# A change to a kernel

A Trainium2 kernel in Tile. Each change is traced through the code before it is run; then its result is given, and at the end why.

## The inputs

From the reference program:

~~~python
D_MODEL = 2048
BATCH = 1
SEQ = 256
DEPTH = 2
N_EVEN = (DEPTH + 1) // 2
N_ODD = DEPTH // 2
N_MEM = 256
ROPE_THETA = 500000.0
ROT_FRAC = 4
EPS = 1e-6
Q_BLOCK = 128
MLA_HEADS = 8
MLA_Q_RANK = 512
MLA_KV_RANK = 256
MLA_NOPE = 128
MLA_ROPE = 64
MLA_V = 128
MOBA_HEADS = 8
MOBA_DH = 128
MOBA_BLOCK = 256
MOBA_TOPK = 3
MOBA_QCHUNK = 32
SWA_HEADS = 16
SWA_KV_HEADS = 2
SWA_DH = 64
SWA_WINDOW = 128
DIL_HEADS = 6
DIL_DH = 128
DIL_PATTERNS = ((128, 1), (512, 4), (2048, 16))
MEM_HEADS = 4
MEM_DH = 128
MEMQ_W = MEM_HEADS * MEM_DH
EVEN_VW = MLA_HEADS * MLA_V + MOBA_HEADS * MOBA_DH + MEMQ_W
EVEN_SPLITS = (MLA_Q_RANK, MLA_KV_RANK, MLA_ROPE, 3 * MOBA_HEADS * MOBA_DH, MEMQ_W, EVEN_VW)
EVEN_IN = sum(EVEN_SPLITS)
ODD_VW = SWA_HEADS * SWA_DH + DIL_HEADS * DIL_DH + MEMQ_W
ODD_SPLITS = ((SWA_HEADS + 2 * SWA_KV_HEADS) * SWA_DH, 3 * DIL_HEADS * DIL_DH, MEMQ_W, ODD_VW)
ODD_IN = sum(ODD_SPLITS)
kernel_name = "hybrid_mla_moba_swa_dilated_memory"
def setup_inputs(seed: int = 0) -> dict:
    key = jax.random.key(seed)
    ks = jax.random.split(key, 20)
    def dense(k, shape):
        return jax.random.normal(k, shape, jnp.float32) * shape[-2] ** -0.5
    def gain(k, shape):
        return 1.0 + 0.02 * jax.random.normal(k, shape, jnp.float32)
    return {
        "x": jax.random.normal(ks[0], (BATCH, SEQ, D_MODEL), jnp.float32),
        "mem": jax.random.normal(ks[1], (BATCH, N_MEM, D_MODEL), jnp.float32),
        "ev_norm_g": gain(ks[2], (N_EVEN, D_MODEL)),
        "ev_w_in": dense(ks[3], (N_EVEN, D_MODEL, EVEN_IN)),
        "ev_q_norm_g": gain(ks[4], (N_EVEN, MLA_Q_RANK)),
        "ev_w_uq": dense(ks[5], (N_EVEN, MLA_Q_RANK, MLA_HEADS * (MLA_NOPE + MLA_ROPE))),
        "ev_kv_norm_g": gain(ks[6], (N_EVEN, MLA_KV_RANK)),
        "ev_w_ukv": dense(ks[7], (N_EVEN, MLA_KV_RANK, MLA_HEADS * (MLA_NOPE + MLA_V))),
        "ev_mem_norm_g": gain(ks[8], (N_EVEN, D_MODEL)),
        "ev_w_mem_kv": dense(ks[9], (N_EVEN, D_MODEL, 2 * MEMQ_W)),
        "ev_w_out": dense(ks[10], (N_EVEN, EVEN_VW, D_MODEL)),
        "od_norm_g": gain(ks[11], (N_ODD, D_MODEL)),
        "od_w_in": dense(ks[12], (N_ODD, D_MODEL, ODD_IN)),
        "od_sinks": 0.5 * jax.random.normal(ks[13], (N_ODD, SWA_HEADS), jnp.float32),
        "od_mem_norm_g": gain(ks[14], (N_ODD, D_MODEL)),
        "od_w_mem_kv": dense(ks[15], (N_ODD, D_MODEL, 2 * MEMQ_W)),
        "od_w_out": dense(ks[16], (N_ODD, ODD_VW, D_MODEL)),
        "final_norm_g": gain(ks[17], (D_MODEL,)),
    }
def setup_inputs(seed=0):
    import zlib
    import numpy as np
    out = dict(_drawn_inputs(seed))
    spreads = {}
    factors = {'ev_norm_g': 8.0,
     'ev_q_norm_g': 8.0,
     'ev_kv_norm_g': 8.0,
     'ev_mem_norm_g': 8.0,
     'od_norm_g': 8.0,
     'od_sinks': 180.256,
     'od_mem_norm_g': 8.0,
     'final_norm_g': 22.65}
    for name, (base, spread) in spreads.items():
        noise = np.random.default_rng([zlib.crc32(name.encode()), seed]).standard_normal(out[name].shape)
        drawn = base * np.exp(spread * noise) if base else spread * noise
        out[name] = __import__('jax').numpy.asarray(drawn.astype(out[name].dtype))
    for name, factor in factors.items():
        out[name] = (out[name] * factor).astype(out[name].dtype)
    return out
~~~

## The kernel

This version passes the check below. Parts that the changes do not touch are left out, as marked.

~~~python
from collections import deque
from contextlib import ExitStack
import numpy as np
import concourse.bass as bass
import concourse.tile as tile
from concourse import mybir
from concourse._compat import with_exitstack
F32 = mybir.dt.float32
F32R = mybir.dt.float32r
AF = mybir.ActivationFunctionType
OP = mybir.AluOpType
PSUM = bass.MemoryType.PSUM
DRAM = bass.MemoryType.DRAM
S = 256
D = 2048
EPS = 1e-6
NEG = -1e30
HB = 4
RB = 4
AHEAD = HB - 1
NQK = 11
NBIG = 4
NSPL = 4
XIN, XSQ, MSQ = 9, 16, 24
LEAD = 32
WCOLS, BCOL = 1088, 24
def _cols(start, n=128):
    return np.arange(start, start + n)
class Grp:
    def __init__(self, kind, parts, order=None):
        self.kind, self.parts = kind, parts
        if kind == "b":
            if order is None:
                (_, cols, kt, _), = parts
                order = [(0, m, k) for m in range(len(cols)) for k in range(kt)]
            self.order = order
            assert len(order) % 8 == 0
            self.sizes = [1024] * (len(order) // 8)
        else:
            self.mat, self.cols, self.kt, self.rows = parts[0]
            self.nc = len(self.cols)
            self.sizes = [2 * self.nc] * (self.kt // 2)
    def pack(self, mats):
        if self.kind == "a":
            w = mats[self.mat] if self.rows is None else mats[self.mat][self.rows]
            w = w[:, self.cols].reshape(self.kt // 2, 2, 128, self.nc)
            return w.transpose(0, 2, 1, 3).reshape(-1)
        out = np.empty((len(self.order), 128, 128), np.float32)
        for i, (mat, cols, kt, rows) in enumerate(self.parts):
            w = mats[mat] if rows is None else mats[mat][rows]
            w = w[:, np.concatenate(cols)].reshape(kt, 128, len(cols), 128)
            at = [j for j, t in enumerate(self.order) if t[0] == i]
            out[at] = w[[self.order[j][2] for j in at], :, [self.order[j][1] for j in at], :]
        return out.reshape(-1, 8, 128, 128).transpose(0, 2, 1, 3).reshape(-1)
# ... lines 55 to 57 left out
def _gate0(kt):
    return _cols(4416 + kt * 128)
def _rows1():
    r = []
    for k in KORD1:
        if k < 8:
            r.append(np.concatenate([_cols(k * 64, 64), _cols((k + 8) * 64, 64)]))
        else:
            r.append(_cols(k * 128))
    return np.concatenate(r)
def _gate1(kt):
    if kt < 8:
        return 4096 + np.concatenate([_cols(kt * 64, 64), _cols((kt + 8) * 64, 64)])
    return 4096 + _cols(kt * 128)
def _plan():
    p = []
    def add(name, kind, mat, cols, kt, rows=None, order=None):
        p.append((name, Grp(kind, [(mat, cols, kt, rows)], order)))
# ... lines 76 to 135 left out
NLAY = 1280
G_EV, G_EVM, G_OD, G_ODM, G_Q, G_KV = 0, 16, 32, 48, 64, 68
def _consts():
    f = np.float32
    def tab(rot):
        inv = (f(1.0) / (f(500000.0) ** (np.arange(0, rot, 2, dtype=f) / f(rot)))).astype(f)
        ang = (np.arange(S, dtype=f)[:, None] * inv[None, :]).astype(f)
        return np.cos(ang).T.astype(f), np.sin(ang).T.astype(f)
# ... lines 144 to 159 left out
    dist = qi - ki
    def blocks(m):
        return np.concatenate([m[0:128, 0:128], m[128:256, 0:256]], axis=1)
    l0[:, 512:896] = blocks(np.where(dist >= 0, f(0), f(NEG)))
    l1 = c[:, C_LAY + NLAY:]
    c16, s16 = tab(16)
    l1[:, 0:256] = 1.0
    for p in range(128):
        r = p % 64
        if r < 16:
            l1[p, 0:256] = c16[r % 8]
            l1[p, 256:512] = -s16[r % 8] if r < 8 else s16[r % 8]
    l1[:, 512:896] = blocks(np.where((dist >= 0) & (dist <= 127), f(0), f(NEG)))
    cnt = ((dist >= 0) & (dist <= 128)).astype(f) + ((dist >= 0) & (dist % 4 == 0)) \
        + ((dist >= 0) & (dist % 16 == 0))
    ln = np.log(np.maximum(cnt, 1.0).astype(np.float64)) * np.sqrt(128.0)
    l1[:, 896:1280] = blocks(np.where(cnt > 0, ln, NEG).astype(f))
    return c
@with_exitstack
def body(ctx, tc, xr, xT, memT, memr, wall, gains, fing, sinks, consts, out):
    nc = tc.nc
    plan = _plan()
    pers = ctx.enter_context(tc.tile_pool(name="pers", bufs=1))
    wp = ctx.enter_context(tc.tile_pool(name="wp", bufs=1))
    work = ctx.enter_context(tc.tile_pool(name="work", bufs=1))
    small = ctx.enter_context(tc.tile_pool(name="small", bufs=1))
    ps = ctx.enter_context(tc.tile_pool(name="ps", bufs=1, space=PSUM))
    dram = ctx.enter_context(tc.tile_pool(name="dram", bufs=1, space=DRAM))
    ctx.enter_context(tc.manual_schedule())
    class Free:
        def __init__(self, name, n, shape, pool=None, dt=F32):
            self.name = name
            self.free = deque((pool or pers).tile(shape, dt, name=f"{name}{i}") for i in range(n))
            self.low = n
        def get(self):
            assert self.free, f"no {self.name} left"
            t = self.free.popleft()
            self.low = min(self.low, len(self.free))
            return t
        def put(self, t):
            self.free.append(t)
    pers.tile([128, LEAD], F32, name="lead")
    bufA = pers.tile([128, 18, 512], F32R, name="bufA")
    bufB = pers.tile([128, 20, 512], F32R, name="bufB")
    cst = small.tile([128, C_LAY], F32, name="cst")
    lay = small.tile([128, NLAY], F32, name="lay")
    gn = small.tile([128, 70], F32, name="gn")
    snk = small.tile([128, 2, 16], F32, name="snk")
    ones = small.tile([128, 128], F32, name="ones")
    warm = small.tile([128, 2], F32, name="warm")
    mhalf = small.tile([128, 2], F32, name="mhalf")
    Rm = small.tile([128, 256], F32, name="Rm")
    rm = small.tile([128, 2], F32, name="rm")
    kpe = [None, bufA[:, 16, :], bufA[:, 17, :]]
    kc = [None, bufB[:, 16, :]]
    vz = small.tile([128, 2, 128], F32, name="vz")
    vzr = bufB[:, 19, :].rearrange("p (a s c) -> p a s c", a=2, s=2)
    qk = Free("qk", NQK, [128, 256])
    big = Free("big", NBIG, [128, 1024])
    vr = Free("vr", 2, [128, 1024], dt=F32R)
    spl = Free("spl", NSPL, [128, 512], dt=F32R)
    osg = qk
    banks = Free("at", 4, [128, 512], ps)
    ident = cst[:, C_ID:C_ID + 128]
    x1d = dram.tile([4, 128, 1024], F32, name="x1d")
    def wtile(tag, n=256, bufs=2):
        return (small if n < 256 else work).tile([128, n], F32, name=tag, tag=tag, bufs=bufs)
    sizes, offs, kinds = [], [], []
    first = {}
    o = 0
    for name, g in plan:
        first[name] = len(sizes)
        for s in g.sizes:
            sizes.append(s)
            kinds.append(g.kind)
            offs.append(o)
            o += 128 * s
    npieces = len(sizes)
    inserts = {}
    for j in range(4):
# ... lines 240 to 254 left out
    for i in range(npieces):
        stream += inserts.get(i, [])
        if i not in early:
            stream.append(("w", i))
    X, XB = {}, {}
    st8 = {"dma": 0, "use": 0, "inflight": 0}
    raws, splits = {}, {}
    def issue(it):
        if it[0] in "we":
            i = it[1]
            n = sizes[i]
            t = wp.tile([128, 1024], F32, name="raw", tag="raw", bufs=RB)
            src = bass.AP(tensor=wall.tensor, offset=wall.offset + offs[i], ap=[[n, 128], [1, n]])
            nc.sync.dma_start(t[:, :n], src)
            raws[it] = t
        elif it[0] in "mq":
            t = wp.tile([128, 1024], F32, name="raw", tag="raw", bufs=RB)
# ... lines 272 to 274 left out
        elif it[0] == "g":
            for h in range(4):
                t = qk.get()
                GF.append(t)
                nc.sync.dma_start(t, bass.AP(tensor=fing.tensor, offset=fing.offset + 256 * (4 * it[1] + h),
                                             ap=[[0, 128], [1, 256]]))
        elif it[0] == "c":
            nc.sync.dma_start(cst, consts[:, 0:C_LAY])
            nc.sync.dma_start(lay, consts[:, C_LAY:C_LAY + NLAY])
            nc.sync.dma_start(snk[:, 0, :], bass.AP(tensor=sinks.tensor, offset=sinks.offset, ap=[[0, 128], [1, 16]]))
        else:
            t = big.get()
            nc.sync.dma_start(t, (None, xr, x1d)[it[1]][it[2]])
            X[it[1], it[2]] = t.rearrange("p (t c) -> p t c", t=2)
            XB[it[1], it[2]] = t
    def dma_ahead():
        while st8["dma"] < len(stream):
            if st8["dma"] == 1:
                nc.sync.dma_start(gn, gains)
            it = stream[st8["dma"]]
            if it[0] in "wemq":
                if st8["inflight"] == RB:
                    return
                st8["inflight"] += 1
            issue(it)
            st8["dma"] += 1
    later = []
    def consume(it, late=False):
        if it[0] in "we":
# ... lines 304 to 309 left out
            else:
                c = BCOL if kinds[i] == "b" else 0
                hi, lo = (wp.tile([128, WCOLS], F32R, name=h, tag=h, bufs=HB)[:, c:c + 1024] for h in ("hi", "lo"))
            nc.scalar.activation(hi[:, :n], raw[:, :n], AF.Copy)
            splits[i] = (hi, lo)
            def sub():
                nc.vector.tensor_tensor(lo[:, :n], raw[:, :n], hi[:, :n].bitcast(F32), op=OP.subtract)
                st8["inflight"] -= 1
                dma_ahead()
# ... lines 319 to 322 left out
        elif it[0] == "m":
# ... lines 324 to 326 left out
            for k in range(4):
                kt = 4 * j + k
                m = raw[:, 256 * k:256 * (k + 1)]
                g = gn[:, gc + kt:gc + kt + 1]
                nc.scalar.activation(dst[:, kt, 0:256], m, AF.Copy, scale=g)
                nc.vector.scalar_tensor_tensor(dst[:, kt, 256:512], m, g, dst[:, kt, 0:256].bitcast(F32),
                                               op0=OP.mult, op1=OP.subtract)
# ... lines 334 to 341 left out
    GF, nsq = [], [0, 0]
    def ensure(n, late=False):
        n = min(n, npieces)
        while n not in splits and st8["use"] < len(stream) and (n < npieces):
            it = stream[st8["use"]]
            consume(it, late and it == ("w", n))
            st8["use"] += 1
            dma_ahead()
    def sumsq(acc, src, first):
        if first:
            nc.scalar.activation(acc, src, AF.Square)
        else:
            n = src.shape[-1]
            t = wtile("sq", 512, 1)
            nc.scalar.activation(t[:, 0:n], src, AF.Square)
            nc.vector.tensor_tensor(acc, acc, t[:, 0:n], op=OP.add)
    active, queue = [], deque()
    ctl = {"i": 0, "gap": 0, "pace": 5, "max": 4, "heads": 0}
    def launch(g):
        active.append(g)
    def head(g):
        ctl["heads"] += 1
        yield from g
        ctl["heads"] -= 1
    def run_bg():
        ctl["gap"] += 1
        if queue and ctl["heads"] < ctl["max"] and ctl["gap"] >= ctl["pace"]:
            active.append(head(queue.popleft()))
            ctl["gap"] = 0
        for g in list(active):
            try:
                next(g)
            except StopIteration:
                active.remove(g)
    mmring = deque()
    def mmtile():
        if len(mmring) == 4:
            mmring.popleft()["force"]()
        mmring.append({})
        return ps.tile([128, 512], F32, name="mm", tag="mm", bufs=4), mmring[-1]
    def g_evac(slots, evac):
        it = evac()
        left = [1]
        def force():
            if left:
                left.clear()
                for _ in it:
                    pass
        for r in slots:
            r["force"] = force
        yield
        while left:
            try:
                next(it)
# ... lines 396 to 399 left out
    def step(halves):
        i = ctl["i"]
        ensure(i)
        done = []
        halves(*splits[i], 0, done)
        while later:
            later.pop(0)()
        for g in done:
# ... lines 408 to 411 left out
        del splits[i]
        ensure(i + AHEAD, True)
        for g in done:
            launch(g)
        run_bg()
        ctl["i"] = i + 1
    pos = {"g": 0}
    def run(name, xv, evac):
# ... lines 420 to 423 left out
        if g.kind == "b":
# ... lines 425 to 427 left out
            def piece(chunk):
                def mm(hi, lo, half, done):
                    for s, (u, m, kt) in list(enumerate(chunk))[4 * half:4 * half + 4]:
# ... lines 431 to 435 left out
                        c = slice(128 * s, 128 * s + 128)
                        nc.tensor.matmul(p, hi[:, c], x, start=kt == 0, stop=False, skip_group_check=True)
                        nc.tensor.matmul(p[:, 0:256], lo[:, c], x[:, 0:256], start=False,
                                         stop=last, skip_group_check=True)
# ... lines 440 to 444 left out
        else:
            n = g.nc
            def piece(k0):
                def mm(hi, lo, half, done):
# ... lines 449 to 454 left out
                    for t in range(2):
                        p = cur[t][0][:, 0:n]
                        xh = x[:, 128 * t:128 * t + 128]
                        xl = x[:, 256 + 128 * t:256 + 128 * t + 128]
                        nc.tensor.matmul(p, xh, hi[:, w], start=kt == 0, stop=False, skip_group_check=True)
                        nc.tensor.matmul(p, xh, lo[:, w], start=False, stop=False, skip_group_check=True)
                        nc.tensor.matmul(p, xl, hi[:, w], start=False, stop=kt == g.kt - 1,
                                         skip_group_check=True)
                    if kt == g.kt - 1:
                        done.append(g_evac([cur[0][1], cur[1][1]], lambda: evac(0, [cur[0][0], cur[1][0]])))
# ... lines 465 to 467 left out
    def fold(p, o, R=None):
        t = wtile("tmp", bufs=2)
        nc.scalar.activation(t, p[:, 256:512], AF.Copy)
        yield
        nc.vector.tensor_tensor(o, p[:, 0:256], t, op=OP.add)
        if R is not None:
            nc.vector.tensor_tensor(o, o, R, op=OP.mult)
    def split(src, dst):
        hi, lo = (dst[:, 0], dst[:, 1]) if len(dst.shape) == 3 else (dst[:, 0:256], dst[:, 256:512])
        nc.scalar.activation(hi, src, AF.Copy)
        yield
        nc.vector.tensor_tensor(lo, src, hi.bitcast(F32), op=OP.subtract)
    SH16 = [(i + 16) % 32 for i in range(32)]
    SH8 = [i ^ 8 if i < 16 else i for i in range(32)]
    def rope(t, cs, sn, n, mask):
        sw = wtile("rope", bufs=1)
        nc.vector.stream_shuffle(sw[0:n], t[0:n], mask)
        nc.gpsimd.tensor_tensor(t[0:n], t[0:n], cs[0:n], op=OP.mult)
        nc.gpsimd.tensor_tensor(sw[0:n], sw[0:n], sn[0:n], op=OP.mult)
        def add():
            yield
            nc.vector.tensor_tensor(t[0:n], t[0:n], sw[0:n], op=OP.add)
        launch(add())
    def rope32(t):
        rope(t, cst[:, C_R32C:C_R32C + 256], cst[:, C_R32S:C_R32S + 256], 32, SH16)
    def rope_l(t, mask):
        rope(t, lay[:, 0:256], lay[:, 256:512], 128, mask)
    def rsqrt(s, n, r, w=2):
        nc.vector.tensor_scalar(s[:, 0:w], s[:, 0:w], 1.0 / n, EPS, op0=OP.mult, op1=OP.add)
        nc.gpsimd.tensor_tensor(s[:, 2:2 + w], s[:, 0:w], mhalf[:, 0:w], op=OP.pow)
        yield
        nc.vector.tensor_tensor(s[:, 4:4 + w], s[:, 2:2 + w], s[:, 2:2 + w], op=OP.mult)
        nc.vector.tensor_tensor(s[:, 4:4 + w], s[:, 4:4 + w], s[:, 0:w], op=OP.mult)
        nc.vector.tensor_scalar(s[:, 4:4 + w], s[:, 4:4 + w], -0.5, 1.5, op0=OP.mult, op1=OP.add)
        nc.vector.tensor_tensor(r, s[:, 4:4 + w], s[:, 2:2 + w], op=OP.mult)
    def g_bcast(col, pb, R):
        rb = wtile("rb", 256, 1)
        for t in range(2):
            nc.vector.tensor_scalar(rb[:, 128 * t:128 * t + 128], ones, col[:, t:t + 1], None, op0=OP.mult)
        yield
        yield
        yield
        for t in range(2):
            nc.tensor.matmul(pb[:, 128 * t:128 * t + 128], rb[:, 128 * t:128 * t + 128], ident,
                             start=True, stop=True)
        yield
        nc.scalar.activation(R, pb[:, 0:256], AF.Copy)
        banks.put(pb)
    def g_rms(acc, n, R):
        while not banks.free:
            yield
        pc = banks.get()
        for t in range(2):
            for h in range(2):
                nc.tensor.matmul(pc[:, t:t + 1], acc[:, 256 * h + 128 * t:256 * h + 128 * t + 128], ones[:, 0:1],
                                 start=h == 0, stop=h == 1)
        s = wtile("st", 8, 8)
        yield
        nc.vector.tensor_tensor(s[:, 0:2], pc[:, 0:2], rx, op=OP.mult)
        nc.vector.tensor_tensor(s[:, 0:2], s[:, 0:2], rx, op=OP.mult)
        yield from rsqrt(s, n, s[:, 6:8])
        nc.vector.tensor_tensor(s[:, 6:8], s[:, 6:8], rx, op=OP.mult)
        yield from g_bcast(s[:, 6:8], pc, R)
    def g_rows(u, acc, n, col, R):
        while nsq[u] < 4:
            yield
        yield
        yield from g_rstd(acc, col, n)
        yield
        while not banks.free:
            yield
        yield from g_bcast(col, banks.get(), R)
    def scaled_split(t, gcol, R, dst):
        g = gn[:, gcol:gcol + 1]
        nc.gpsimd.tensor_tensor(t, t, R, op=OP.mult)
        yield
        nc.scalar.activation(dst[:, 0:256], t, AF.Copy, scale=g)
        yield
        nc.vector.scalar_tensor_tensor(dst[:, 256:512], t, g, dst[:, 0:256].bitcast(F32),
                                       op0=OP.mult, op1=OP.subtract)
    def rowsq(src, acc):
        nc.scalar.activation(wtile("sq", 512, 1), src, AF.Square, accum_out=acc)
    def g_rstd(ss, r, n):
        s = wtile("st", 8, 8)
        nc.vector.tensor_reduce(s[:, 0:2], ss[:, :, 0:4], axis=mybir.AxisListType.X, op=OP.add)
        yield from rsqrt(s, n, r)
    def g_xnorm(xi, r, dst, flag):
        def quarter(j):
            xn = X.pop((xi, j))
            for t in range(2):
                nc.vector.tensor_scalar(xn[:, t, :], xn[:, t, :], r[:, t:t + 1], None, op0=OP.mult)
            for _ in range(4):
                yield
            while len(banks.free) < 2:
                yield
            bs = [banks.get(), banks.get()]
            for h in range(2):
                for k in range(2):
                    for t in range(2):
                        c = 256 * h + 128 * k
                        nc.tensor.transpose(bs[h][:, 256 * k + 128 * t:256 * k + 128 * t + 128],
                                            xn[:, t, c:c + 128], ident)
            big.put(XB.pop((xi, j)))
            yield
            for h in range(3):
                for k in range(2):
                    kt = 4 * j + 2 * h + k
                    if h < 2:
                        nc.scalar.activation(dst[:, kt, 0:256], bs[h][:, 256 * k:256 * k + 256], AF.Copy,
                                             scale=gn[:, G_OD + kt:G_OD + kt + 1])
                    if h > 0:
                        kt -= 2
                        nc.vector.scalar_tensor_tensor(
                            dst[:, kt, 256:512], bs[h - 1][:, 256 * k:256 * k + 256], gn[:, G_OD + kt:G_OD + kt + 1],
                            dst[:, kt, 0:256].bitcast(F32), op0=OP.mult, op1=OP.subtract)
                        flag.append(kt)
                if h > 0:
                    banks.put(bs[h - 1])
                if h < 2:
                    yield
        for j in range(4):
            launch(quarter(j))
            for _ in range(5):
                yield
    Y, SG, OT = {}, {}, {}
    def put_y(kt, y):
        dst, done = Y["buf"][:, kt, :], Y["done"]
        yield from split(y, dst)
        done.add(kt)
    def g_finish(kt, po):
        if kt in SG:
            sg = SG.pop(kt)
            y = wtile("y", bufs=1)
            nc.vector.tensor_tensor(y, po[:, 0:256], sg, op=OP.mult)
            osg.put(sg)
            banks.put(po)
            yield
            yield from put_y(kt, y)
        else:
            t = osg.get()
            nc.scalar.activation(t, po[:, 0:256], AF.Copy)
            banks.put(po)
            OT[kt] = t
    def g_gate(kt, gf):
        yield
        e = wtile("e", bufs=2)
        nc.scalar.activation(e, gf, AF.Tanh, scale=0.5)
        nc.scalar.activation(e, e, AF.Copy, bias=0.5, scale=0.5)
        yield
        if kt in OT:
            o_ = OT.pop(kt)
            nc.gpsimd.tensor_tensor(gf, gf, o_, op=OP.mult)
            y = wtile("y", bufs=1)
            nc.vector.tensor_tensor(y, gf, e, op=OP.mult)
            osg.put(o_)
            yield
            yield from put_y(kt, y)
        else:
            t = osg.get()
            nc.gpsimd.tensor_tensor(t, gf, e, op=OP.mult)
            SG[kt] = t
    def gate_evac(kts, R=None):
        def evac(m, p):
            gf = wtile("gf", bufs=2)
            yield from fold(p, gf, R)
            launch(g_gate(kts[m], gf))
        return evac
    CUTS3 = (slice(0, 128), slice(128, 384))
    CUTS2 = (slice(0, 256), slice(256, 512))
    def g_softmax(sc, cuts, mask, scale, sink, out):
        P = wtile("P", 512, 4)
        s = wtile("st", 8, 8)
        out.append(P)
        if mask is None:
            nc.vector.tensor_reduce(s[:, 0:2], sc.rearrange("p (t k) -> p t k", t=2),
                                    axis=mybir.AxisListType.X, op=OP.max)
        else:
            for t, c in enumerate(cuts):
                nc.vector.tensor_tensor_reduce(P[:, c], sc[:, c], mask[:, c], 1.0, -3.0e38, OP.add, OP.max,
                                               s[:, t:t + 1])
        if sink is None:
            nc.vector.tensor_scalar(s[:, 2:4], s[:, 0:2], -scale, None, op0=OP.mult)
        else:
            nc.vector.tensor_scalar(s[:, 2:4], s[:, 0:2], -scale, snk[:, 1, sink:sink + 1],
                                    op0=OP.mult, op1=OP.min)
        yield
        src = sc if mask is None else P
        for t, c in enumerate(cuts):
            nc.scalar.activation(P[:, c], src[:, c], AF.Exp, bias=s[:, 2 + t:3 + t], scale=scale,
                                 accum_out=s[:, 4 + t:5 + t])
        if sink is not None:
            nc.scalar.activation(s[:, 6:8], s[:, 2:4], AF.Exp, bias=snk[:, 0, sink:sink + 1])
        yield
        if sink is not None:
            nc.vector.tensor_tensor(s[:, 4:6], s[:, 4:6], s[:, 6:8], op=OP.add)
        nc.vector.reciprocal(s[:, 6:8], s[:, 4:6])
        yield
        c0, c1 = cuts
        nc.scalar.activation(P[:, c1], P[:, c1], AF.Copy, scale=s[:, 7:8])
        nc.vector.tensor_scalar(P[:, c0], P[:, c0], s[:, 6:7], None, op0=OP.mult)
        yield
        yield
        yield
    def g_transposed(P, pt, blocks, out):
        for dst, b in enumerate(blocks):
            nc.tensor.transpose(pt[:, 128 * dst:128 * dst + 128], P[:, 128 * b:128 * b + 128], ident)
        T = work.tile([128, 512], F32R, name="PT", tag="PT", bufs=2)
        n = 128 * len(blocks)
        if n == 512:
            while not spl.free:
                yield
            hi, lo = T, spl.get()
            out.append((hi, lo))
        else:
            hi, lo = T[:, 0:256], T[:, 256:512]
            out.append((hi, lo, P[:, 256:n]))
        m = hi.shape[-1]
        yield
        nc.scalar.activation(hi, pt[:, 0:m], AF.Copy)
        if m < n:
            nc.scalar.activation(P[:, m:n], pt[:, m:n], AF.Copy)
        yield
        nc.vector.tensor_tensor(lo, pt[:, 0:m], hi.bitcast(F32), op=OP.subtract)
        yield
        yield
    def g_split(raws, out):
        while len(spl.free) < len(raws):
            yield
        gs = []
        for t, r, c in raws:
            u = spl.get()
            out.append(u)
            gs.append(split(t[r, c:256], u.rearrange("p (s c) -> p s c", s=2)[r, :, c:256]))
        for g in gs:
            next(g)
        yield
        for g in gs:
            next(g, None)
        yield
        yield
    def mm3(o, q, k, q0, first=True, last=True):
        for i, (a, b) in enumerate(((0, 0), (0, 256), (256, 0))):
            nc.tensor.matmul(o, q[:, a + q0:a + q0 + 128], k[:, b:b + 256], start=first and i == 0,
                             stop=last and i == 2, skip_group_check=True)
    def mm1(o, q, k, first=True, last=True):
        nc.tensor.matmul(o, q[:, 0:128], k[:, 0:128], start=first, stop=last, skip_group_check=True)
    def pv3(po, v, T, st, sp):
        for i, (a, b) in enumerate(((0, 0), (0, 1), (1, 0))):
            nc.tensor.matmul(po, v[a], T[b], start=st and i == 0, stop=sp and i == 2, skip_group_check=True)
    def pv_causal(po, v, T, st=True, sp=True):
        pv3(po[:, 0:256], v[0:2], T[0:2], st, False)
        nc.tensor.matmul(po[:, 128:256], v[2], T[2], start=False, stop=sp, skip_group_check=True)
    class Val:
        def __init__(self, n, mem=False, u=None):
            self.n, self.ready, self.given = n, True, u is not None
            self.us = [u] if self.given else [vr.get() for _ in range(1 + mem)]
            self.parts = [(u[:, 0:512], u[:, 512:1024]) for u in self.us]
            self.second = None if mem else big.get()
        def head(self, c):
            c = slice(c, c + 128)
            return [v[:, c] for v in (*self.parts[0], self.second)]
        def both(self, c, t):
            return [v[:, c:c + 128] for v in self.parts[t]]
        def drop(self):
            self.n -= 1
            if self.n == 0:
                if not self.given:
                    for u in self.us:
                        vr.put(u)
                if self.second is not None:
                    big.put(self.second)
    ALL = slice(0, 128)
    def g_causal(kt, raws, pe, V, vo, mask, scale, free):
        R = []
        yield from g_split([(t, r, (128, 0, 128)[i]) for i, (t, r) in enumerate(raws)], R)
        while not banks.free:
            yield
        b = banks.get()
        mm1(b[:, 0:128], raws[0][0], raws[1][0], True, pe is None)
        if pe is not None:
            mm1(b[:, 0:128], raws[2][0], pe[0], False, True)
        mm3(b[:, 128:384], R[0], R[1], 128, True, pe is None)
        if pe is not None:
            mm3(b[:, 128:384], R[2], pe[1], 128, False, True)
        for t in R:
            spl.put(t)
        for t in free:
            qk.put(t)
        yield
        P, T = [], []
        yield from g_softmax(b, CUTS3, mask, scale, None, P)
        yield from g_transposed(P[0], b, (0, 1, 2), T)
        pv_causal(b, V.head(vo), T[0])
        V.drop()
        yield
        yield from g_finish(kt, b)
    def g_swa(j, q, kc, scale):
        B, P, T, R = [], [], [], []
        yield from g_split([(q, ALL, 128)], R)
        while len(banks.free) < 2:
            yield
        for s in range(2):
            B.append(banks.get())
        rows = slice(0, 64), slice(64, 128)
        for s, r in enumerate(rows):
            mm1(B[s][:, 0:128], q[r], kc[0][r])
        for s, r in enumerate(rows):
            mm3(B[s][:, 128:384], R[0][r], kc[1][r], 128)
        spl.put(R[0])
        qk.put(q)
        yield
        gs = [g_softmax(B[s], CUTS3, lay[:, 512:896], scale, j + 8 * s, P) for s in range(2)]
        for _ in range(6):
            for g in gs:
                next(g)
            yield
        gs = [g_transposed(P[s], B[s], (0, 1, 2), T) for s in range(2)]
        for _ in range(4):
            for g in gs:
                next(g)
            yield
        for s in range(2):
            pv_causal(B[0], (vzr[:, 0, s], vzr[:, 1, s], vz[:, s]), T[s], s == 0, s == 1)
        banks.put(B[1])
        yield
        yield from g_finish(j, B[0])
    def g_mem(kt, q, k, V, vo, layer1=False):
        lag = 0 if V.ready else 2 * (kt - 16)
        while not V.ready:
            yield
        for _ in range(lag):
            yield
        R = []
        yield from g_split([(q, ALL, 0), (k, ALL, 0)], R)
        qk.put(q)
        if layer1:
            qk.put(k)
        else:
            km_drop()
        while not banks.free:
            yield
        b = banks.get()
        for t in range(2):
            mm3(b[:, 256 * t:256 * t + 256], R[0], R[1], 128 * t)
        for t in R:
            spl.put(t)
        yield
        P, T = [], []
        yield from g_softmax(b, CUTS2, None, 128.0 ** -0.5, None, P)
        yield from g_transposed(P[0], b, (0, 2, 1, 3), T)
        for h in range(2):
            pv3(b[:, 0:256], V.both(vo, h), [t[:, 256 * h:256 * h + 256] for t in T[0]], h == 0, h == 1)
        spl.put(T[0][1])
        V.drop()
        yield
        yield from g_finish(kt, b)
    def after(n, g):
        for _ in range(n):
            yield
        yield from g
    def v_evac(V, c0=0, n=512, r=None):
        def evac(m, cur):
            src = [p[:, c0:c0 + n] for p in cur]
            hi, lo = (v[:, 0:n] for v in V.parts[0])
            for o, t in ((hi, 0), (V.second[:, 0:n], 1)):
                if r is None:
                    nc.scalar.activation(o, src[t], AF.Copy)
                else:
                    nc.scalar.activation(o, src[t], AF.Copy, scale=r[:, t:t + 1])
            yield
            if r is None:
# ... lines 839 to 842 left out
    def vm_split(V, src):
        for t in range(2):
            nc.scalar.activation(V.parts[t][0], src[t], AF.Copy, scale=rm[:, t:t + 1])
        yield
        for t in range(2):
            hi, lo = V.parts[t]
            nc.vector.scalar_tensor_tensor(lo, src[t], rm[:, t:t + 1], hi.bitcast(F32), op0=OP.mult, op1=OP.subtract)
    nc.vector.memset(ones, 1.0)
    nc.scalar.activation(warm, ones[:, 0:2], AF.Exp)
    nc.gpsimd.memset(mhalf, -0.5)
    nc.gpsimd.memset(vz, 0.0)
    for i in range(2):
        nc.gpsimd.memset(kpe[1 + i][64 - 64 * i:128 - 64 * i].bitcast(F32), 0.0)
    dma_ahead()
    def xv(buf):
        return lambda kt: buf[:, kt, :]
    def nv(buf, flag):
        def x(kt):
            while kt not in flag:
                run_bg()
            return buf[:, kt, :]
        return x
    KM = [None] * 4
    KB = [big.get()]
    def km_evac(m, p):
        KM[m] = KB[0][:, 256 * m:256 * m + 256]
        yield from fold(p, KM[m])
    def km_drop():
        KB.append(None)
        if len(KB) == 5:
            big.put(KB[0])
    ss = small.tile([128, 2, 5], F32, name="ss")
    ssm = small.tile([128, 2, 4], F32, name="ssm")
    Rx = small.tile([128, 256], F32, name="Rx")
    Rc = small.tile([128, 256], F32, name="Rc")
    rx = small.tile([128, 2], F32, name="rx")
    QM = [None] * 4
    rflag = []
    def g_r0():
        yield from g_rows(0, ss, D, rx, Rx)
        rflag.append(1)
    def g_m0():
        yield from g_rows(1, ssm, D, rm, Rm)
        while len(VM) < 2:
            yield
        for h in range(4):
# ... lines 889 to 896 left out
    VM = []
    def vm0_evac(m, cur):
        t = big.get()
        for i in range(2):
            nc.scalar.activation(t[:, 512 * i:512 * i + 512], cur[i], AF.Copy)
        yield
        VM.append(Val(4, True))
        VM[0].ready = False
        VM.append(t)
    launch(g_r0())
    launch(g_m0())
    for _ in range(2):
# ... lines 909 to 913 left out
    def qm0_evac(m, p):
        QM[m] = qk.get()
        yield from fold(p, QM[m])
        launch(g_q0(m))
    def g_q0(m):
        while not rflag:
            yield
        yield
        nc.vector.tensor_tensor(QM[m], QM[m], Rx, op=OP.mult)
        queue.append(after(3, g_mem(YM + m, QM[m], KM[m], VM[0], 128 * m)))
    def qm_evac(m, p):
        QM[m] = qk.get()
        yield from fold(p, QM[m])
        queue.append(after(3, g_mem(YM + m, QM[m], KM[m], VM[0], 128 * m, True)))
    Y["buf"], Y["done"] = bufB, set()
    YM = 16
    run("qm0", xv(bufA), qm0_evac)
    CR = [None] * 6
# ... lines 932 to 934 left out
        for _ in range(3):
# ... lines 936 to 939 left out
        gs = [scaled_split(CR[m], gc + i, Rc, bufB[:, 8 + m, :]) for i, m in enumerate(ms)]
# ... lines 941 to 947 left out
    HALF = slice(0, 64), slice(64, 128)
    def g_kpe(t):
        gs = [split(t[r], kpe[1 + i][r]) for i, r in enumerate(HALF)]
        for g in gs:
            next(g)
        yield
        for g in gs:
            next(g, None)
        yield
        nc.scalar.activation(t[HALF[1], 128:256], t[HALF[1], 0:128], AF.Copy)
        for i, r in enumerate(HALF):
            nc.gpsimd.memset(t[HALF[1 - i], 128 * i:128 * i + 128], 0.0)
# ... lines 960 to 982 left out
    QN, QR, KN = [None] * 8, [None] * 4, [None] * 8
    causal = lay[:, 512:896]
    def mla_group(g):
        V = Val(4)
        h0 = 4 * g
        run(f"ukvv{g}", ckv, v_evac(V))
        def kn(m, p):
            KN[h0 + m] = qk.get()
            yield from fold(p, KN[h0 + m])
# ... lines 992 to 1012 left out
    for g in range(2):
        V = Val(4)
        run(f"bv{g}", xv(bufA), v_evac(V, r=rx))
        KH = {}
        def kq_evac(base, V=V, KH=KH):
            def evac(m, p):
                h = base + m // 2
                t = qk.get()
                yield from fold(p, t, Rx)
                rope32(t)
                KH[m] = t
                if m % 2:
                    queue.append(after(3, g_causal(8 + h, [(t, ALL), (KH[m - 1], ALL)], None, V, 128 * (h % 4), causal,
                                                   128.0 ** -0.5, [t, KH[m - 1]])))
            return evac
        run(f"bqk{g}", xv(bufA), kq_evac(4 * g))
    run("gC0", xv(bufA), gate_evac(range(8, 16), Rx))
    def yv(order):
        buf, done = Y["buf"], Y["done"]
        def x(k):
            kt = order[k]
            while kt not in done:
                run_bg()
            return buf[:, kt, :]
        return x
    def wo_evac(xi, j):
        def evac(m, cur):
            x = X[xi, j]
            for t in range(2):
                nc.vector.tensor_tensor(x[:, t, :], cur[t], x[:, t, :], op=OP.add)
            yield
            for t in range(2):
                rowsq(x[:, t, :], ss[:, t, j:j + 1])
            if xi == 1:
                nc.sync.dma_start(x1d[j], XB[xi, j])
            else:
                for t in range(2):
                    final_gain(x[:, t, :], x[:, t, :], j)
        return evac
    def final_gain(o, x, j):
        for h in range(2):
            c = slice(256 * h, 256 * h + 256)
            nc.gpsimd.tensor_tensor(o[:, c], x[:, c], GF[2 * j + h], op=OP.mult)
# ... lines 1056 to 1061 left out
    def g_x1():
        yield
        yield
        yield from g_rstd(ss, rx, D)
        yield from g_xnorm(1, rx, bufB, x1flag)
    launch(g_x1())
    def km1_evac(m, p):
        KM[m] = qk.get()
        yield from fold(p, KM[m])
        yield
        nc.vector.tensor_tensor(KM[m], KM[m], Rm, op=OP.mult)
    run("mk1", xv(bufA), km1_evac)
    VM[:] = [Val(4, True)]
    run("mv1", xv(bufA), lambda m, cur: vm_split(VM[0], cur))
    Y["buf"], Y["done"] = bufA, set()
    YM = 14
    run("qm1", nv(bufB, x1flag), qm_evac)
    V0 = Val(3, u=bufB[:, 17:19, :].rearrange("p a b -> p (a b)"))
    v0_evac = v_evac(V0, 128, 384)
    nc.scalar.activation(bufB[:, 19, :], cst[:, 0:512], AF.Copy, scale=0.0)
    def v1a_evac(m, cur):
        yield from v0_evac(m, cur)
        for s in range(2):
            c = slice(64 * s, 64 * s + 64)
            nc.vector.tensor_copy(vz[:, s, c], cur[1][:, c])
            nc.vector.tensor_copy(vzr[:, 0, s, c], cur[0][:, c])
            nc.vector.tensor_tensor(vzr[:, 1, s, c], cur[0][:, c], vzr[:, 0, s, c].bitcast(F32), op=OP.subtract)
    run("v1a", xv(bufB), v1a_evac)
    def kc_evac(m, p):
        t = kc[0] = qk.get()
        yield from fold(p, t)
        rope_l(t, SH8)
        launch(after(3, split(t, kc[1])))
    def qc_evac(j):
        def evac(m, p):
            t = qk.get()
            yield from fold(p, t)
            rope_l(t, SH8)
            queue.append(after(3, g_swa(j, t, kc, 64.0 ** -0.5)))
        return evac
# ... lines 1102 to 1108 left out
    KD = {}
    def d_evac(h):
        def evac(m, p):
            t = qk.get()
            yield from fold(p, t)
            rope32(t)
            KD[m] = t
            if m % 2:
                queue.append(after(3, g_causal(8 + h, [(t, ALL), (KD[m - 1], ALL)], None, V0 if h < 3 else V1,
                                               128 * (h % 3), lay[:, 896:1280], 128.0 ** -0.5,
                                               [t, KD[m - 1]])))
        return evac
    for h in range(6):
        run(f"d{h}", xv(bufB), d_evac(h))
        if h < 3:
            run(f"g1{8 + h}", xv(bufB), gate_evac([4 + h]))
    qk.put(kc[0])
    run("gC1", xv(bufB), gate_evac((7, 8, 9, 10, 11, 12, 13)))
    for j in range(3):
        run(f"wo1{j}", yv(KORD1), wo_evac(2, j))
    def g_last(t, p, lag):
        for _ in range(lag):
            yield
        x = X[2, 3][:, t, :]
        s = wtile("st", 8, 8)
        q = wtile("P", 512, 4)
        lo, hi = slice(0, 256), slice(256, 512)
        for c in (lo, hi):
            nc.vector.tensor_tensor(x[:, c], p[:, c], x[:, c], op=OP.add)
        nc.scalar.activation(q[:, lo], x[:, lo], AF.Square, accum_out=ss[:, t, 3:4])
        nc.vector.tensor_tensor_reduce(q[:, hi], x[:, hi], x[:, hi], 1.0, 0.0, OP.mult, OP.add, ss[:, t, 4:5])
        nc.vector.tensor_reduce(s[:, 0:1], ss[:, t, :], axis=mybir.AxisListType.X, op=OP.add)
        yield
        a, b, u = s[:, 0:1], s[:, 1:2], s[:, 2:3]
        nc.vector.tensor_scalar(a, a, 1.0 / D, EPS, op0=OP.mult, op1=OP.add)
        nc.gpsimd.tensor_tensor(b, a, mhalf[:, 0:1], op=OP.pow)
        yield
        nc.vector.scalar_tensor_tensor(u, b, a, b, op0=OP.mult, op1=OP.mult)
        nc.vector.tensor_scalar(u, u, -0.5, 1.5, op0=OP.mult, op1=OP.add)
        r = rx[:, t:t + 1]
        nc.vector.tensor_tensor(r, u, b, op=OP.mult)
        yield
        def leave(j, c, e):
            o = X[2, j][:, t, c]
            if j == 3:
                for h in range(c.start // 256, c.stop // 256):
                    k = slice(256 * h, 256 * h + 256)
                    nc.vector.scalar_tensor_tensor(x[:, k], x[:, k], r, GF[6 + h], op0=OP.mult, op1=OP.mult)
            elif e is nc.scalar:
                nc.scalar.activation(o, o, AF.Copy, scale=r)
            else:
                nc.vector.tensor_scalar(o, o, r, None, op0=OP.mult)
            (nc.sync if e is nc.vector else nc.scalar).dma_start(
                out[j][:, 512 * t + c.start:512 * t + c.stop], o)
# ... lines 1163 to 1168 left out
    y1 = yv(KORD1)
    n = len(plan[-1][1].sizes)
    for t in range(2):
        p, slot = mmtile()
        slot["force"] = lambda: None
        for i in range(n):
            ensure(npieces - n + i)
            hi, lo = splits[npieces - n + i]
            for h in range(2):
# ... lines 1178 to 1180 left out
                xl = x[:, 256 + 128 * t:256 + 128 * t + 128]
                nc.tensor.matmul(p, xh, hi[:, w], start=i + h == 0, stop=False, skip_group_check=True)
                nc.tensor.matmul(p, xh, lo[:, w], start=False, stop=False, skip_group_check=True)
                nc.tensor.matmul(p, xl, hi[:, w], start=False, stop=i + h == n, skip_group_check=True)
                while later:
                    later.pop(0)()
                if h:
                    ensure(npieces - n + i + AHEAD, True)
                run_bg()
        if t == 0:
            launch(g_last(0, p, 2))
    while active:
        run_bg()
    for _ in g_last(1, p, 0):
        pass
def _t_layout(a):
    return np.ascontiguousarray(a.T.reshape(4, 4, 128, S).transpose(0, 2, 1, 3).reshape(4, 128, 4 * S))
def _row_layout(a):
    return np.ascontiguousarray(a.reshape(2, 128, 4, 512).transpose(2, 1, 0, 3).reshape(4, 128, 1024))
def kernel(**inputs):
# ... lines 1201 to 1220 left out
    args = [nc.dram_tensor("in_" + k, v.shape, mybir.dt.from_np(v.dtype), kind="ExternalInput").ap()
            for k, v in arrays.items()]
    args.append(nc.dram_tensor("out", (4, 128, 4 * S), F32, kind="ExternalOutput").ap())
# ... lines 1224 to 1229 left out
~~~

## The check

Each version is built for the chip and then run in the instruction-level simulator with its race detector on. The run must end, and the outputs must be finite and agree with the reference within bounds. A version can fail by a data race, a semaphore race, a deadlock, NaN or inf, wrong values, a read of memory that it has not written, or a refusal by the build. The simulator fills memory that was never written with NaN and refuses most reads of bytes that still belong to an earlier tile. Tile gives a tile its slot at its first write; tiles of one tag take their slots in the order in which the code first writes them, while other ready work may be reordered; a deadlock over slots is found when the kernel is built.

## Change 1, to the kernel above

~~~diff
--- before.py
+++ after.py
@@ -18,11 +18,12 @@
 HB = 4
 RB = 4
 AHEAD = HB - 1
-NQK = 11
+NQK = 16
 NBIG = 4
 NSPL = 4
 XIN, XSQ, MSQ = 9, 16, 24
 LEAD = 32
+WAIT = 10
 WCOLS, BCOL = 1088, 24
 def _cols(start, n=128):
     return np.arange(start, start + n)
@@ -219,6 +220,8 @@
     vr = Free("vr", 2, [128, 1024], dt=F32R)
     spl = Free("spl", NSPL, [128, 512], dt=F32R)
     osg = qk
+    pp = Free("P", 5, [128, 512], work)
+    ptp = Free("PT", 4, [128, 512], work, F32R)
     banks = Free("at", 4, [128, 512], ps)
     ident = cst[:, C_ID:C_ID + 128]
     x1d = dram.tile([4, 128, 1024], F32, name="x1d")
@@ -356,14 +359,23 @@
             nc.scalar.activation(t[:, 0:n], src, AF.Square)
             nc.vector.tensor_tensor(acc, acc, t[:, 0:n], op=OP.add)
     active, queue = [], deque()
-    ctl = {"i": 0, "gap": 0, "pace": 5, "max": 4, "heads": 0}
+    ctl = {"i": 0, "gap": 0, "pace": 5, "max": 4, "heads": 0, "tick": 0, "meet": -1}
     def launch(g):
         active.append(g)
     def head(g):
         ctl["heads"] += 1
         yield from g
         ctl["heads"] -= 1
+    def g_call():
+        ctl["meet"] = ctl["tick"] + 1
+        yield
+    def g_meet():
+        for _ in range(WAIT):
+            if ctl["meet"] == ctl["tick"]:
+                return
+            yield
     def run_bg():
+        ctl["tick"] += 1
         ctl["gap"] += 1
         if queue and ctl["heads"] < ctl["max"] and ctl["gap"] >= ctl["pace"]:
             active.append(head(queue.popleft()))
@@ -521,7 +533,7 @@
             for h in range(2):
                 nc.tensor.matmul(pc[:, t:t + 1], acc[:, 256 * h + 128 * t:256 * h + 128 * t + 128], ones[:, 0:1],
                                  start=h == 0, stop=h == 1)
-        s = wtile("st", 8, 8)
+        s = wtile("st", 8, 16)
         yield
         nc.vector.tensor_tensor(s[:, 0:2], pc[:, 0:2], rx, op=OP.mult)
         nc.vector.tensor_tensor(s[:, 0:2], s[:, 0:2], rx, op=OP.mult)
@@ -548,7 +560,7 @@
     def rowsq(src, acc):
         nc.scalar.activation(wtile("sq", 512, 1), src, AF.Square, accum_out=acc)
     def g_rstd(ss, r, n):
-        s = wtile("st", 8, 8)
+        s = wtile("st", 8, 16)
         nc.vector.tensor_reduce(s[:, 0:2], ss[:, :, 0:4], axis=mybir.AxisListType.X, op=OP.add)
         yield from rsqrt(s, n, r)
     def g_xnorm(xi, r, dst, flag):
@@ -597,7 +609,7 @@
     def g_finish(kt, po):
         if kt in SG:
             sg = SG.pop(kt)
-            y = wtile("y", bufs=1)
+            y = wtile("y", bufs=2)
             nc.vector.tensor_tensor(y, po[:, 0:256], sg, op=OP.mult)
             osg.put(sg)
             banks.put(po)
@@ -617,7 +629,7 @@
         if kt in OT:
             o_ = OT.pop(kt)
             nc.gpsimd.tensor_tensor(gf, gf, o_, op=OP.mult)
-            y = wtile("y", bufs=1)
+            y = wtile("y", bufs=2)
             nc.vector.tensor_tensor(y, gf, e, op=OP.mult)
             osg.put(o_)
             yield
@@ -634,10 +646,8 @@
         return evac
     CUTS3 = (slice(0, 128), slice(128, 384))
     CUTS2 = (slice(0, 256), slice(256, 512))
-    def g_softmax(sc, cuts, mask, scale, sink, out):
-        P = wtile("P", 512, 4)
-        s = wtile("st", 8, 8)
-        out.append(P)
+    def g_softmax(sc, cuts, mask, scale, sink, P):
+        s = wtile("st", 8, 16)
         if mask is None:
             nc.vector.tensor_reduce(s[:, 0:2], sc.rearrange("p (t k) -> p t k", t=2),
                                     axis=mybir.AxisListType.X, op=OP.max)
@@ -668,10 +678,9 @@
         yield
         yield
         yield
-    def g_transposed(P, pt, blocks, out):
+    def g_transposed(P, pt, blocks, T, out):
         for dst, b in enumerate(blocks):
             nc.tensor.transpose(pt[:, 128 * dst:128 * dst + 128], P[:, 128 * b:128 * b + 128], ident)
-        T = work.tile([128, 512], F32R, name="PT", tag="PT", bufs=2)
         n = 128 * len(blocks)
         if n == 512:
             while not spl.free:
@@ -740,9 +749,10 @@
     def g_causal(kt, raws, pe, V, vo, mask, scale, free):
         R = []
         yield from g_split([(t, r, (128, 0, 128)[i]) for i, (t, r) in enumerate(raws)], R)
-        while not banks.free:
-            yield
-        b = banks.get()
+        while not (banks.free and pp.free):
+            yield
+        b, P = banks.get(), pp.get()
+        yield from g_call()
         mm1(b[:, 0:128], raws[0][0], raws[1][0], True, pe is None)
         if pe is not None:
             mm1(b[:, 0:128], raws[2][0], pe[0], False, True)
@@ -754,20 +764,28 @@
         for t in free:
             qk.put(t)
         yield
-        P, T = [], []
         yield from g_softmax(b, CUTS3, mask, scale, None, P)
-        yield from g_transposed(P[0], b, (0, 1, 2), T)
+        yield from g_meet()
+        while not ptp.free:
+            yield
+        T, PT = [], ptp.get()
+        yield from g_transposed(P, b, (0, 1, 2), PT, T)
+        yield from g_meet()
         pv_causal(b, V.head(vo), T[0])
+        pp.put(P)
+        ptp.put(PT)
         V.drop()
         yield
         yield from g_finish(kt, b)
     def g_swa(j, q, kc, scale):
-        B, P, T, R = [], [], [], []
+        B, T, R = [], [], []
         yield from g_split([(q, ALL, 128)], R)
-        while len(banks.free) < 2:
+        while len(banks.free) < 2 or len(pp.free) < 2:
             yield
         for s in range(2):
             B.append(banks.get())
+        P = [pp.get() for s in range(2)]
+        yield from g_call()
         rows = slice(0, 64), slice(64, 128)
         for s, r in enumerate(rows):
             mm1(B[s][:, 0:128], q[r], kc[0][r])
@@ -776,19 +794,28 @@
         spl.put(R[0])
         qk.put(q)
         yield
-        gs = [g_softmax(B[s], CUTS3, lay[:, 512:896], scale, j + 8 * s, P) for s in range(2)]
+        gs = [g_softmax(B[s], CUTS3, lay[:, 512:896], scale, j + 8 * s, P[s]) for s in range(2)]
         for _ in range(6):
             for g in gs:
                 next(g)
             yield
-        gs = [g_transposed(P[s], B[s], (0, 1, 2), T) for s in range(2)]
+        yield from g_meet()
+        while len(ptp.free) < 2:
+            yield
+        PT = [ptp.get() for s in range(2)]
+        gs = [g_transposed(P[s], B[s], (0, 1, 2), PT[s], T) for s in range(2)]
         for _ in range(4):
             for g in gs:
                 next(g)
             yield
         for s in range(2):
-            pv_causal(B[0], (vzr[:, 0, s], vzr[:, 1, s], vz[:, s]), T[s], s == 0, s == 1)
+            pv3(B[0][:, 0:256], (vzr[:, 0, s], vzr[:, 1, s]), T[s][0:2], s == 0, False)
+        for s in range(2):
+            nc.tensor.matmul(B[0][:, 128:256], vz[:, s], T[s][2], start=False, stop=s == 1, skip_group_check=True)
         banks.put(B[1])
+        for s in range(2):
+            pp.put(P[s])
+            ptp.put(PT[s])
         yield
         yield from g_finish(j, B[0])
     def g_mem(kt, q, k, V, vo, layer1=False):
@@ -804,20 +831,24 @@
             qk.put(k)
         else:
             km_drop()
-        while not banks.free:
-            yield
-        b = banks.get()
+        while not (banks.free and pp.free):
+            yield
+        b, P = banks.get(), pp.get()
         for t in range(2):
             mm3(b[:, 256 * t:256 * t + 256], R[0], R[1], 128 * t)
         for t in R:
             spl.put(t)
         yield
-        P, T = [], []
         yield from g_softmax(b, CUTS2, None, 128.0 ** -0.5, None, P)
-        yield from g_transposed(P[0], b, (0, 2, 1, 3), T)
+        while not ptp.free:
+            yield
+        T, PT = [], ptp.get()
+        yield from g_transposed(P, b, (0, 2, 1, 3), PT, T)
         for h in range(2):
             pv3(b[:, 0:256], V.both(vo, h), [t[:, 256 * h:256 * h + 256] for t in T[0]], h == 0, h == 1)
         spl.put(T[0][1])
+        pp.put(P)
+        ptp.put(PT)
         V.drop()
         yield
         yield from g_finish(kt, b)
@@ -1130,8 +1161,8 @@
         for _ in range(lag):
             yield
         x = X[2, 3][:, t, :]
-        s = wtile("st", 8, 8)
-        q = wtile("P", 512, 4)
+        s = wtile("st", 8, 16)
+        q = pp.get()
         lo, hi = slice(0, 256), slice(256, 512)
         for c in (lo, hi):
             nc.vector.tensor_tensor(x[:, c], p[:, c], x[:, c], op=OP.add)
~~~

### Trace

1. The hunks, in order.
 - Constants: `NQK` 11 to 16, and a new `WAIT = 10`.
 - New lists `pp` (5 tiles of [128, 512] F32) and `ptp` (4 tiles of [128, 512] F32R), both in pool `work`.
 - `ctl` gains `tick` and `meet`; `g_call` and `g_meet` are new; `run_bg` counts ticks.
 - Tag `st` goes from 8 to 16 slots and tag `y` from 1 to 2.
 - `g_softmax` and `g_transposed` receive P and T from the caller. Tags `P` (4 slots) and `PT` (2 slots) disappear.
 - `g_causal`, `g_swa` and `g_mem` take and return `pp` and `ptp` tiles. The first two also call and meet.
 - `g_swa` orders its PV matmuls anew. `g_last` takes its scratch from `pp`.

2. Names and first writes. In `g_softmax` a masked P gets its first write from `tensor_tensor_reduce(P[:, c], ...)` over 0:384 (CUTS3). An unmasked P is written by Exp over 0:512 (CUTS2). The transposes read blocks 0, 1, 2, or 0, 2, 1, 3. Every block read was written, so the new P holds no unwritten column that is used.

3. PT. For n = 384, `hi, lo = T[:, 0:256], T[:, 256:512]`, both written before `pv_causal`. The third operand `P[:, 256:384]` is rewritten by ScalarE from `pt[:, 256:384]`. `pp.put(P)` follows the matmul that reads it in every caller, so the next owner's writes come later in program order and are tracked by tile. This place is in order.

4. Generator counts in `g_swa`. `g_softmax` yields 1 + 1 + 1 + 3 = 6 times, and the loop takes 6. `g_transposed` with three blocks yields 4 times, and the loop takes 4. `T` is appended in order s = 0, 1. The counts match.

5. PV order in `g_swa`. The first `pv3` (s = 0) has start on `B[0][:, 0:256]`, clearing the bank's bits and overwriting 256 columns. The second `pv3` adds, then two tails add to 128:256, the last with stop. No second start intervenes, and the transposed data in `B[0]` was evacuated before the start. The sum is the same set of products.

6. Do the free lists form a cycle? `banks` and `pp` are tested together and taken together, so neither is held while the other is awaited. `g_swa` takes two `ptp` tiles at once. A `g_mem` holding one `ptp` may wait for `spl` inside `g_transposed`. At most 4 heads exist. Holders of R tiles wait for a bank and a P, and in layer 0 at most two banks and two P tiles belong to two other heads, so they proceed and return `spl`. In layer 1 `g_swa` holds one `spl` and two P tiles: two of them use 4 of 5, a third waits, and the first two need only `ptp` (4 tiles). `g_meet` ends after 10 yields. No cycle appears.

7. `g_last` takes `pp.get()` twice and returns neither. All heads are through by then, because `yv` waits for every k in `done`. Five are free and two are used, so the assert holds.

8. Timing of `qk` tiles. Each SWA head keeps 2 banks and 2 P tiles through 1 + 1 + 6 ticks, up to 10 more in `g_meet`, then 4: about 22. Two fit in four banks, and while both hold them no third can call, so the waits tend to run out. Heads are therefore slower than before, and more q, K, `SG` tiles wait in `qk`. Is 16 enough, and is `kc[0]` read by the last SWA head before `qk.put(kc[0])`? The runs that issue `qc_evac` (lines 1102 to 1108) and most of `_plan` are left out, so the tick count between them cannot be formed. This stays open; 16 against 11 gives five more tiles of slack.

9. SBUF space in bytes per partition, from printed lines. `pers`: lead 128, bufA 18·512·4 = 36864, bufB 20·512·4 = 40960, qk 16·1024 = 16384, big 16384, vr 8192, spl 8192. Together 127104.

10. `wp`: raw 4·4096 = 16384, hi and lo 2·4·1088·4 = 34816. Together 51200, running total 178304.

11. `small`: cst holds at least the 128-column identity and two 256-column tables, 640 columns = 2560 bytes (`_consts` is partly left out). lay 5120, gn 280, snk 128, ones 512, warm and mhalf 16, Rm 1024, rm 8, vz 1024, ss 40, ssm 32, Rx and Rc 2048, rx 8, st 16·32 = 512. Together 13312, and 128 more with tiles rounded up to 32 bytes. Running total 191744.

12. `work`: tmp 2048, sq 2048, rope 1024, rb 1024, y 2048, e 2048, gf 2048, P 5·2048 = 10240, PT 4·2048 = 8192. Together 30720. Total 222464 bytes, 217.25 KiB, before any tile in the left-out lines.

13. The limit. The Trainium skill's SBUF page gives 224 KiB active per partition and about 208 KiB after the 16 KiB descriptor scratch, that is about 212,800 bytes. The sum is about 9,600 above it. Does the same sum contradict the version that passes? Subtract qk 5120, P 2048, PT 4096, y 1024 and st 256, 12544 in all: 209920 before, about 2,900 under the limit. The passing version fits and the new one does not.

14. Could something release the space? The lists hold separately named tiles, so they share no slots, and all pools stay open through `ctx`. Old tags `P` and `PT` are already absent from the sum. Only a smaller scratch reservation, made where `kernel` creates `nc`, could help, since every printed DMA is on sync or scalar. Those lines are left out. With all 224 KiB (229376) the sum would fit by 6912 bytes.

15. Weighing. The data flow of the new lists, the PV order and the waits close. Two items remain: the space total, which exceeds the ordinary limit on every schedule and is met at build, and the tightness of `qk`, whose exhaustion would also be an assert while building. A late SWA head reading `kc[0]` would give wrong values, but cannot be counted out. The forecast is a refusal for lack of SBUF space, with the unseen scratch setting as the main reason it might pass instead.

Verdict before the run: the build refuses it (chance of passing: 36 in 100).

### Result

The version passed the check. It also gave the right result on a Trainium2 chip.

## Why change 1 passed

A near version deadlocked:

~~~text
DeadlockException: Deadlock detected!
Tile y_2271 (needed by I-2272, InstTensorTensor from kernel.py::611) is waiting for a slot of tag 'y' (without tag= or offset=, a tile's tag is its name) of pool 'work' (bufs=1); all of that tag's slots are held by y_2269.
Tile raw_2311 (needed by I-2312, InstDMACopy from kernel.py::269) is waiting for a slot of tag 'raw' (without tag= or offset=, a tile's tag is its name) of pool 'wp' (bufs=4); all of that tag's slots are held by raw_2128, raw_2180, raw_2221, raw_2267.
[cut]
~~~

From that version to this one (the hunks that bear on the fault; 14 others are left out):

~~~diff
--- before.py
+++ after.py
@@ -608,5 +610,5 @@
         if kt in SG:
             sg = SG.pop(kt)
-            y = wtile("y", bufs=1)
+            y = wtile("y", bufs=2)
             nc.vector.tensor_tensor(y, po[:, 0:256], sg, op=OP.mult)
             osg.put(sg)
@@ -628,5 +630,5 @@
             o_ = OT.pop(kt)
             nc.gpsimd.tensor_tensor(gf, gf, o_, op=OP.mult)
-            y = wtile("y", bufs=1)
+            y = wtile("y", bufs=2)
             nc.vector.tensor_tensor(y, gf, e, op=OP.mult)
             osg.put(o_)
~~~

The easiest place to break is the lifetime of `y`. `g_finish` writes it with `nc.vector.tensor_tensor(y, po[:, 0:256], sg, op=OP.mult)`. It then yields, `put_y` runs the ScalarE copy and yields again, and only then does the subtract in `split` read `y` for the last time. A second generator that reaches its own `y` within those ticks emits its write first. With one slot, that Vector write waits for a release that needs the subtract behind it on the same in-order queue.

The near version had `wtile("y", bufs=1)`. Its message shows this: `y_2271`, needed by I-2272 at the multiply in `g_finish`, waits while `y_2269` holds the only slot. The adjacent ids likely mean two generators resumed in one `run_bg` pass. `g_meet` likely made this more frequent, since it can release waiting heads in the same tick; the hunks that would show it in the near version are left out. The `raw_2311` wait is likely a consequence.

The `bufs=2` lines in `g_finish` and `g_gate` let both tiles live. The build found no deadlock, so no third `y` closed such a cycle in this schedule. The kernel before change 1 kept one slot safely, likely because its heads had no meeting point. `pp` and `ptp` additionally make heads wait in the generator before they emit a write. The message as cut names neither `P` nor `PT`, and their separate effect was not run.

The trace in hindsight. Step 13's conclusion that the new version does not fit went wrong, and so did step 15's forecast of a refusal that rests on it. The arithmetic recounts: 222336 bytes, 222464 with the rounding, against 209920 before the change. The assumed limit of about 212,800 did not bind this build, which passed. Step 14 holds and had the hint: every printed DMA is on sync or scalar, so nothing printed needs the Pool descriptor scratch, and the sum fits 229376. If the sum holds, this build had more than the skill page's usual figure of about 208 KiB to use; a smaller scratch reservation, as in step 14, would explain that, but the run does not show why.

No step followed the lifetime of `y`; step 12 counted only its bytes. Step 1 listed "tag `y` from 1 to 2" and step 6 looked for cycles only among free lists. Following `y = wtile("y", bufs=2)` through the two yields before `lo`, beside `if ctl["meet"] == ctl["tick"]`, would have shown the new risk and its cover.

Step 8 left `qk` and `kc[0]` open. The pass shows that neither list exhaustion nor wrong values occurred.

To carry over. When a change makes generators resume in the same tick, count the tiles of each tag alive between first write and last read across their yields, and compare with `bufs`. Do not forecast a space refusal from the 16 KiB descriptor scratch alone when every printed DMA is issued from sync or scalar and the lines where `kernel` creates `nc`, which can make a smaller scratch reservation, are left out.
